# A change to a kernel

A Trainium2 kernel in raw Bass. Each change is traced through the code before it is run; then its result is given, and at the end why.

## The inputs

From the reference program:

~~~python
D_MODEL = 1024
BATCH = 1
SEQ = 128
DEPTH = 2
DEC_BATCH = 1
DEC_SEQ = 128
PAST_LEN = 128
GRID_W = 64
BLOCK = 128
WINDOW = 128
ROPE_BASE = 10000.0
A_HEADS = 8
A_KV_HEADS = 2
A_GROUP = A_HEADS // A_KV_HEADS
A_HEAD_DIM = 64
A_SCALE = A_HEAD_DIM ** -0.5
MLA_HEADS = 8
MLA_Q_RANK = 256
MLA_KV_RANK = 128
MLA_NOPE_DIM = 64
MLA_ROPE_DIM = 32
MLA_V_DIM = 64
MLA_SCALE = (MLA_NOPE_DIM + MLA_ROPE_DIM) ** -0.5
A_Q_W = A_HEADS * A_HEAD_DIM
A_KV_W = A_KV_HEADS * A_HEAD_DIM
AB_SPLITS = (A_Q_W, A_Q_W + A_KV_W, A_Q_W + 2 * A_KV_W,
             A_Q_W + 2 * A_KV_W + MLA_Q_RANK,
             A_Q_W + 2 * A_KV_W + MLA_Q_RANK + MLA_KV_RANK)
AB_IN_W = A_Q_W + 2 * A_KV_W + MLA_Q_RANK + MLA_KV_RANK + MLA_ROPE_DIM
AB_OUT_W = A_Q_W + MLA_HEADS * MLA_V_DIM
S5_WIDTH = D_MODEL
S5_GROUP_CH = 16
S5_GROUPS = S5_WIDTH // S5_GROUP_CH
S5_STATE = 64
N_EXPERTS = 64
TOP_K = 6
EXPERT_FF = 128
SHARED_FF = 128
ROUTED_SCALE = 2.5
N_EVEN = (DEPTH + 1) // 2
LN_EPS = 1e-5
~~~

The reference program's inputs, by name, type and shape:

~~~text
x_prompt: float32 [1, 128, 1024]
x_sample: float32 [1, 128, 1024]
c: float32 [1, 1024]
cache_attn_k: float32 [1, 1, 128, 2, 64]
cache_attn_v: float32 [1, 1, 128, 2, 64]
cache_mla_ckv: float32 [1, 1, 128, 128]
cache_mla_krope: float32 [1, 1, 128, 32]
state_ssm: float32 [1, 1, 2, 2, 64, 64]
c_ctx: float32 [1024]
ada_w: float32 [2, 1024, 6144]
ada_b: float32 [2, 6144]
ln_mix_g: float32 [2, 1024]
ln_mix_b: float32 [2, 1024]
ln_ffn_g: float32 [2, 1024]
ln_ffn_b: float32 [2, 1024]
w_in_ab: float32 [1, 1024, 1184]
attn_sink: float32 [1, 8]
mla_q_norm: float32 [1, 256]
mla_kv_norm: float32 [1, 128]
mla_w_uq: float32 [1, 256, 768]
mla_w_ukv: float32 [1, 128, 1024]
w_out_ab: float32 [1, 1024, 1024]
w_in_c: float32 [1, 1024, 1024]
s5_lam_re: float32 [1, 2, 64, 64]
s5_lam_im: float32 [1, 2, 64, 64]
s5_log_dt: float32 [1, 2, 64]
s5_b_re: float32 [1, 2, 64, 64, 16]
s5_b_im: float32 [1, 2, 64, 64, 16]
s5_c_re: float32 [1, 2, 64, 16, 64]
s5_c_im: float32 [1, 2, 64, 16, 64]
s5_d: float32 [1, 1024]
w_out_c: float32 [1, 1024, 2048]
router_w: float32 [2, 1024, 64]
router_bias: float32 [2, 64]
exp_w_gate: float32 [2, 64, 1024, 128]
exp_w_up: float32 [2, 64, 1024, 128]
exp_w_down: float32 [2, 64, 128, 1024]
sh_w_gate: float32 [2, 1024, 128]
sh_w_up: float32 [2, 1024, 128]
sh_w_down: float32 [2, 128, 1024]
~~~

## The kernel

This version passes the check below. Parts that the changes do not touch are left out, as marked.

~~~python
import math
from contextlib import ExitStack
import numpy as np
import concourse.bass as bass
from concourse import mybir
F32 = mybir.dt.float32
F32R = mybir.dt.float32r
U32 = mybir.dt.uint32
ALU = mybir.AluOpType
ACT = mybir.ActivationFunctionType
AX_X = mybir.AxisListType.X
P = 128
D = 1024
KD = D // P
# ... lines 15 to 34 left out
SLOT = 3 * KD * FF
SIDE = 8
# ... lines 37 to 42 left out
NAT = G5 // 4
PFW = 140
def wait(eng, sem, value):
    if not isinstance(value, int) or value > 0:
        eng.wait_ge(sem, value)
def shape_constants():
# ... lines 49 to 54 left out
    pos = np.stack([tok // GRID_W, tok % GRID_W], 1).astype(np.float32)
    def rope(width):
        quarter = width // 4
        inv = (np.float32(ROPE_BASE) ** (-np.arange(quarter, dtype=np.float32) / np.float32(quarter))).astype(np.float32)
        ang = (pos[:, :, None] * inv[None, None, :]).astype(np.float32)
        return np.stack([np.cos(ang), np.sin(ang)], 1).astype(np.float32).reshape(TOK, -1)
    table = np.concatenate([ident, rope(HD), rope(ROPE), np.tile(np.arange(NE, dtype=np.float32), (P, 1))], 1)
    return np.ascontiguousarray(np.concatenate([table, sel], 1))
def route_constants():
    out = np.zeros((P, R_W), np.float32)
    out[:, R_TRI:R_TRI + P] = np.triu(np.ones((P, P), np.float32), 1)
    out[:, R_ONE:R_ONE + P] = 1.0
    out[:, R_EV:R_EV + P] = P * np.arange(P, dtype=np.float32)[:, None] + np.arange(P, dtype=np.float32)[None] - NO_ROW
# ... lines 68 to 73 stand in the diff
    groups = lambda x: np.ascontiguousarray(x.reshape((2, 4, NAT) + x.shape[2:]))
    par = np.zeros((2, P5, 4, NAT, 4), np.float32)
    for i, name in enumerate(("s5_lam_re", "s5_lam_im")):
        par[:, :, i] = groups(a[name]).transpose(0, 3, 2, 1)
    par[:, :, 2] = groups(a["s5_log_dt"]).transpose(0, 2, 1)[:, None]
    par[0, :, 3], par[1, :, 3] = 1.0, -1.0
    state = np.asarray(inputs["state_ssm"], dtype=np.float32)[0, 0].reshape(2, 2, 4, NAT, P5)
    x0 = state.transpose(0, 4, 3, 1, 2)
    b = np.stack([groups(a["s5_b_re"]), groups(a["s5_b_im"])])
    c = np.stack([groups(a["s5_c_re"]), groups(a["s5_c_im"])])
    b0 = np.zeros((2, P5, NAT, 2, 4, 2, C5), np.float32)
    for d in range(2):
        b0[d, :, :, :, :, d, :] = b[:, d].transpose(3, 2, 0, 1, 4)
# ... lines 87 to 116 left out
    return np.concatenate(halves, axis=3)
def build(nc, t, outs):
# ... lines 119 to 121 left out
    with top:
        def sb(name, shape, dt=F32, scope=top):
            return scope.enter_context(nc.sbuf_tensor(name, shape, dt))
        layer_sems = []
        def sem(name):
            layer_sems.append(nc.alloc_semaphore(name=name))
            return layer_sems[-1]
        def lasting_sem(name):
            return nc.alloc_semaphore(name=name)
        PS = top.enter_context(nc.psum_tensor("PS", [P, 8, 512], F32))
# ... lines 132 to 134 left out
        G = sb("G", [P, 2, REQ, D])
        COL = sb("COL", [P, 4, REQ, KD])
# ... lines 137 to 141 left out
        pf_d = nc.dram_tensor("s5_power_pack", [P, NAT, PFW], F32, kind="Internal").ap()
# ... lines 143 to 162 left out
        def store(eng, out, in_):
            n_out[0] += 16
            eng.dma_start(out, in_).then_inc(s_out, 16)
        cs = sb("conditioning", [P, KD, 32])
        late_rows = G[:, 1, 0, 0:512].rearrange("p (n x) -> p n x", n=2)
        cond_ready = lasting_sem("conditioning_ready")
        ffn0_columns, mix1_columns, ffn1_columns = [lasting_sem(n + "_columns_landed") for n in ("ffn0", "mix1", "ffn1")]
        gate_landed = [[lasting_sem(f"gate_{n}{l}_landed") for n in ("mix", "ffn")] for l in range(DEPTH)]
        part_landed = [sem(f"part_slice_landed{j}") for j in range(SIDE)]
        part_bias_landed, part_used = sem("part_bias_landed"), sem("part_slices_used")
        part_ready, part_stored = sem("part_rows_ready"), sem("part_rows_stored")
        PARTS = [(0, 2), (0, 3), (0, 4), (0, 5), (1, 0), (1, 1), (1, 2), (1, 3), (1, 4), (1, 5)]
        def part_slice(sp, w, k, slot, landed):
            l, part = PARTS[w]
            view = t["ada_w"][l].rearrange("(p k) n -> p k n", k=KD)
            sp.dma_start(slot, view[:, k, part * D:(part + 1) * D]).then_inc(landed, 16)
        def part_bias(sp, w, bias, landed):
            l, part = PARTS[w]
            for r in range(REQ):
                sp.dma_start(bias[r:P:32, :], t["ada_b"][l, part * D:(part + 1) * D].rearrange("(q n) -> q n", q=4)).then_inc(landed, 16)
        def part_product(pe, bank, k, slot, col=0, first=0, last=KD - 1):
            for q in range(4):
                mm = pe.matmul(PS[32 * q:32 * q + 32, bank, col:col + 256], cs[:, k, :], slot[:, q * 256:q * 256 + 256],
                               start=(k == first), stop=(k == last), skip_group_check=True)
            return mm
        def part_rows(dve, w, rows, bank, bias, col=0):
            return dve.scalar_tensor_tensor(rows[:, :], PS[:, bank, col:col + 256], 1.0 if PARTS[w][1] in (1, 4) else 0.0, bias[:, :], ALU.add, ALU.add)
        def part_store(sp, w, rows, stored):
            for r in range(REQ):
                sp.dma_start(ada_rows[w, r].rearrange("(q n) -> q n", q=4), rows[r:P:32, :]).then_inc(stored, 16)
        def part_columns(sp, w, landed):
            s = {0: 0, 1: 1, 3: 2, 4: 3}[PARTS[w][1]]
            for r in range(REQ):
                sp.dma_start(COL[:, s, r, :], ada_rows[w, r].rearrange("(p k) -> p k", k=KD)).then_inc(landed, 16)
        def part_gate(sp, w, landed, tile=None):
# ... lines 198 to 200 left out
        class Modulate:
# ... lines 202 to 218 left out
            def scalar(self, act):
                act.wait_ge(*self.columns_ready)
                for k in range(KD):
                    if k % 4 == 0:
                        act.wait_ge(self.turned, k // 4 + 1)
                    act.activation(self.HT[:, k, 0:TOK], PS[:, k // 4, k % 4 * P:k % 4 * P + P], ACT.Identity,
                                   bias=COL[:, self.s, 0, k:k + 1], scale=COL[:, self.s + 1, 0, k:k + 1]).then_inc(self.mod[0], 1)
                act.wait_ge(self.mod[0], KD)
                act.activation(self.h[:, :, 0:TOK], self.HT[:, :, 0:TOK], ACT.Copy).then_inc(self.hi[0], 1)
# ... lines 228 to 246 left out
        class Norm:
            def __init__(self, name, l, ffn, banks, out_ready, scope, g_ap, b_ap, tmp=None, gb=None, gate=None, small=None):
# ... lines 249 to 258 left out
                self.std = sem(name + "_std")
# ... lines 260 to 265 left out
            def vector(self, dve):
# ... lines 267 to 272 left out
                def summed(r):
                    dve_step(dve, dve.scalar_tensor_tensor(self.tmp[:, r, :], X[:, r, :], ALPHA, self.tmp[:, r, :], ALU.mult, ALU.add,
                                                           accum_out=self.st[:, r, 0:1]))
                    dve.tensor_scalar(self.st[:, r, 1:2], self.st[:, r, 0:1], 1.0 / D, None, ALU.mult).then_inc(self.mean, 1)
                    dve.tensor_scalar(self.st[:, r, 2:3], self.st[:, r, 0:1], -1.0 / D, None, ALU.mult).then_inc(self.mean, 1)
                def rstd(r):
                    dve.wait_ge(self.std, r + 1)
# ... lines 280 to 296 left out
            def scalar(self, act):
                act.wait_ge(s_eps, 1)
                act_step(act, act.activation(self.rs[:, 0, 3:4], eps[:, 0:1], ACT.Sqrt))
                for r in range(REQ):
                    act.wait_ge(self.mean, 2 * r + 2)
                    act.activation(PS[:, self.banks[2 * r]:self.banks[2 * r] + 2, :].rearrange("p b n -> p (b n)"), self.tmp[:, r, :], ACT.Square,
                                   bias=self.st[:, r, 2:3], accum_out=self.mv[:, r, 0:1]).then_inc(self.var, 1)
                    act.wait_ge(self.var, r + 1)
                    act.activation(self.rs[:, r, 0:1], self.mv[:, r, 0:1], ACT.Sqrt, bias=eps[:, 0:1], scale=1.0 / D).then_inc(self.std, 1)
        class Project:
# ... lines 307 to 328 left out
            def high(self, act, b):
                act.wait_ge(self.landed[b % RING], 16 * (b // RING + 1))
                wait(act, self.mm, 2 * (b - 1))
                if b == 0 and self.half_hi:
                    act.activation(self.wh[0][:, 0:KD // 2, :], self.raw(0)[:, 0:KD // 2, :], ACT.Copy).then_inc(self.half_hi, 1)
                    act.activation(self.wh[0][:, KD // 2:, :], self.raw(0)[:, KD // 2:, :], ACT.Copy).then_inc(self.hi, 1)
                    return
                act.activation(self.wh[b % 2][:, :, :], self.raw(b), ACT.Copy).then_inc(self.hi, 1)
# ... lines 337 to 511 left out
        class S5Tables:
# ... lines 513 to 623 left out
            def more(self, dve):
# ... lines 625 to 640 left out
            def tables(self, act):
# ... lines 642 to 645 left out
                act.activation(pk[1][:, :, :, 1, :], pk[1][:, :, :, 0, :], ACT.Copy, scale=-1.0).then_inc(act_link, 1)
                links["act"] += 1
                packed = links["act"]
                act.wait_ge(self.made, self.MORE)
# ... lines 650 to 662 left out
                act.activation(pk[1][:, :, :, 0, :], pk[1][:, :, :, 1, :], ACT.Copy).then_inc(self.spill, 1)
            def gpsimd(self, pool):
# ... lines 665 to 672 left out
                pool.wait_ge(self.made, self.BASE)
# ... lines 674 to 692 left out
        def mixer0(project_in, project_out_holder):
            proj, merged = project_in.proj, project_in.merged
            ring, ring_landed = project_in.ring, project_in.ring_landed
            ckv, kcv, krc, norms, sink = project_in.ckv, project_in.kcv, project_in.krc, project_in.norms, project_in.sink
            landed = project_in.inputs_landed
            with ExitStack() as scope:
# ... lines 699 to 713 left out
                def mix0_slice(sp, k):
                    sp.dma_start(raw[k % RING][:, 0:2 * D], w_view[:, k, 0:2 * D]).then_inc(w_landed[k % RING], 16)
                with nc.Block() as block:
                    @block.sync
                    def _(sp):
# ... lines 719 to 728 left out
                        for k in range(RING, KD):
                            sp.wait_ge(w_used, k - RING + 1)
                            mix0_slice(sp, k)
                            if k == RING:
                                sp.wait_ge(b_zero, 2)
                                for r in range(REQ):
                                    sp.dma_start(bias0[r:P:32, :], t["ada_b"][0, 0:2 * D].rearrange("(q n) -> q n", q=4)).then_inc(b_landed, 16)
# ... lines 736 to 754 left out
                    def _(pe):
                        pe.wait_ge(cond_ready, 1)
                        for k in range(KD):
                            pe.wait_ge(w_landed[k % RING], 16 * (k // RING + 1))
                            for q in range(4):
                                mm = pe.matmul(PS[32 * q:32 * q + 32, 4, :], cs[:, k, :], raw[k % RING][:, q * 512:q * 512 + 512],
                                               start=(k == 0), stop=(k == KD - 1), skip_group_check=True)
                            mm.then_inc(w_used, 1)
                            if k == KD - 2:
                                pe.wait_ge(s_const, 16)
                                pe.wait_ge(s_x, 32)
                                mod.tensor(pe)
                        pe.wait_ge(rows_ready, 1)
                        for n in range(4):
                            mm = pe.matmul(PS[:, 5, n * 4 * REQ:(n + 1) * 4 * REQ], rows0[:, n * P:n * P + P], table[:, T_SEL:T_W],
                                           start=True, stop=True)
                        mm.then_inc(turned, 1)
                        pe.wait_ge(columns0, 2)
                        pr.p.tensor(pe)
                    @block.scalar
                    def _(act):
                        act.wait_ge(c_landed, 32)
                        act.wait_ge(c_zero, 1)
                        act.activation(cs[:, :, 0:REQ], craw[:, :, :].rearrange("p r k -> p k r"), ACT.Silu).then_inc(cond_ready, 1)
                        s5.scalar(act)
                        mod.scalar(act)
                        pr.p.act_between = lambda act, b: s5.tables(act) if b == 3 else None
                        pr.p.scalar(act)
                        act.wait_ge(pr.p.ready[0], pr.p.count)
                    @block.vector
                    def _(dve):
                        dve.memset(cs[:, :, :], 0.0).then_inc(c_zero, 1)
                        dve.memset(bias0[:, :], 0.0).then_inc(b_zero, 1)
                        dve.memset(project_in.bias[:, :], 0.0).then_inc(b_zero, 1)
                        dve.memset(eps[:, 0:1], LN_EPS)
                        dve.memset(eps[:, 1:2], RMS_EPS).then_inc(s_eps, 1)
                        s5.vector(dve)
                        dve.wait_ge(b_landed, 32)
                        dve.wait_ge(w_used, KD)
                        dve.tensor_tensor(rows0[:, :], PS[:, 4, :], bias0[:, :], ALU.add).then_inc(rows_ready, 1)
                        dve.wait_ge(turned, 1)
                        cols = PS[:, 5, 0:16 * REQ].rearrange("p (n s h r) -> p s r h n", n=4, s=2, h=2)
                        for s in range(2):
                            dve.tensor_scalar(COL[:, s, :, :].rearrange("p r (h n) -> p r h n", h=2), cols[:, s, :, :, :], float(s), None,
                                              ALU.add).then_inc(columns0, 1)
                        mod.vector(dve)
                        pr.p.dve_between = lambda dve, b: s5.more(dve) if b == 1 else None
                        pr.p.vector(dve)
                        dve.wait_ge(pr.p.ready[1], pr.p.count)
                    @block.gpsimd
                    def _(pool):
                        s5.gpsimd(pool)
            with ExitStack() as scope:
# ... lines 808 to 819 left out
                rms = sb("rms", [P, 3, 4], F32, scope)
                rows, bias, bias_landed = project_in.rows, project_in.bias, project_in.bias_landed
                r_used, r_ready, r_stored = part_used, part_ready, part_stored
                junk = sb("junk", [P, RQ], F32, scope)
                roped, kr_roped = sem("rope_done"), sem("mla_k_rope_done")
                a_turn, a_t = sem("a_turned"), [sem("a_turned_act"), sem("a_turned_dve")]
                sq, msq, std, rmsed = sem("rms_squares"), sem("rms_mean"), sem("rms_root"), sem("rms_done")
# ... lines 827 to 839 left out
                def part(pe, w, bank):
                    for k in range(KD):
                        pe.wait_ge(ring_landed[k], 16 * (w + 1))
                        part_product(pe, bank, k, ring[k]).then_inc(r_used, 1)
                def part_out(dve, w, bank):
                    dve.wait_ge(r_used, SIDE * (w + 1))
                    dve.wait_ge(bias_landed, 32 * (w + 1))
                    wait(dve, r_stored, 32 * w)
                    part_rows(dve, w, rows, bank, bias).then_inc(r_ready, 1)
                def part_next(sp, w):
                    for k in range(SIDE):
                        sp.wait_ge(r_used, SIDE * (w - 1) + k + 1)
                        part_slice(sp, w, k, ring[k], ring_landed[k])
                def part_away(sp, w):
                    sp.wait_ge(r_ready, w + 1)
                    part_store(sp, w, rows, r_stored)
                    if w < 2:
                        part_bias(sp, w + 1, bias, bias_landed)
                    sp.wait_ge(r_stored, 32 * (w + 1))
                    if w == 0:
                        part_gate(sp, w, gate_landed[0][0])
                    else:
                        part_columns(sp, w, ffn0_columns)
                for w, at in ((1, atA), (2, atM)):
                    at.pe_between = lambda pe, w=w: part(pe, w, 1)
                    at.pe_resume = lambda pe, w=w: pe.wait_ge(r_ready, w + 1)
# ... lines 866 to 880 left out
                def a_copy(eng, q):
                    src = PS[0:HD, q, :]
                    if q < 4:
                        dst = QT[0:HD, q // 2, q % 2 * 4:q % 2 * 4 + 4, :]
                        src = src.rearrange("p (h t) -> p h t", h=4)
                    else:
                        src = src[:, 0:3 * TOK].rearrange("p (h t) -> p h t", h=3)
                        dst = KT[0:HD, q - 4, :, :]
                    if q % 2 == 0:
                        eng.activation(dst, src, ACT.Copy).then_inc(a_t[0], 1)
                    else:
                        eng.tensor_copy(dst, src).then_inc(a_t[1], 1)
                def kv_copy(eng, i):
                    eng.wait_ge(kv_mm, i + 1)
# ... lines 895 to 897 left out
                    if i % 2 == 0:
                        eng.activation(KM[:, i // 2, hs, 0:NOPE], v[:, :, 0:NOPE], ACT.Copy)
                        eng.activation(VM[:, i // 2, hs, :], v[:, :, NOPE:], ACT.Copy).then_inc(kv_e[0], 1)
                    else:
                        eng.tensor_copy(KM[:, i // 2, hs, 0:NOPE], v[:, :, 0:NOPE])
                        eng.tensor_copy(VM[:, i // 2, hs, :], v[:, :, NOPE:]).then_inc(kv_e[1], 1)
                MB = [2, 3, 4, 5, 6, 7, 0, 1, 2, 3]
                def m_copy(eng, q):
# ... lines 906 to 908 left out
                    if q % 2 == 0:
                        eng.activation(dst, src, ACT.Copy).then_inc(m_t[0], 1)
                    else:
                        eng.tensor_copy(dst, src).then_inc(m_t[1], 1)
                with nc.Block() as block:
                    @block.sync
                    def _(sp):
                        store(sp, k_out[0, 0].rearrange("k h d -> k (h d)"), proj[:, 0, A_K:A_V])
                        store(sp, v_out[0, 0].rearrange("k h d -> k (h d)"), proj[:, 0, A_V:A_CQ])
                        store(sp, kr_out[0, 0], proj[:, 0, A_KR:W_AB])
                        part_next(sp, 1)
                        part_away(sp, 0)
                        sp.wait_ge(rmsed, 4)
                        store(sp, ckv_out[0, 0], ckv[:, 0, :])
                        part_next(sp, 2)
                        part_away(sp, 1)
                        for b in range(1, RING):
# ... lines 926 to 934 stand in the diff
                        for r in range(REQ):
                            act.activation(junk[:, 0:RQ], proj[:, r, A_CQ:A_CKV], ACT.Square, accum_out=rms[:, 0, 2 * r:2 * r + 1]).then_inc(sq, 1)
# ... lines 937 to 947 stand in the diff
                            if q == 0:
                                act.activation(cqT[:, :, :, :], PS[:, 6, :].rearrange("p (k r t) -> p k r t", k=2, r=2), ACT.Copy).then_inc(cT, 1)
                            else:
                                act.activation(ckvT[:, :, :], PS[:, 7, 0:3 * TOK].rearrange("p (s t) -> p s t", s=3), ACT.Copy).then_inc(cT, 1)
                        for i in range(4):
                            act.wait_ge(qm_mm, i + 1)
                            act.activation(QM[:, i // 2, i % 2 * 4:i % 2 * 4 + 4, :], PS[:, i, 0:4 * QK].rearrange("p (h d) -> p h d", h=4),
                                           ACT.Copy).then_inc(qm, 1)
# ... lines 956 to 959 left out
                            m_copy(act, q)
                        atM.scalar(act)
                    @block.vector
# ... lines 963 to 968 stand in the diff
                        for j, n in enumerate((RQ, RKV)):
                            dve.tensor_scalar(rms[:, 1, j:4:2], rms[:, 0, j:4:2], 1.0 / n, RMS_EPS, ALU.mult, ALU.add).then_inc(msq, 1)
                        dve.wait_ge(std, 1)
                        dve_step(dve, dve.reciprocal(rms[:, 0, :], rms[:, 2, :]))
                        dve.wait_ge(landed, 7 * 16)
                        for r in range(REQ):
                            dve.scalar_tensor_tensor(cq[:, r, :], proj[:, r, A_CQ:A_CKV], rms[:, 0, 2 * r:2 * r + 1], norms[:, 0:RQ],
                                                     ALU.mult, ALU.mult).then_inc(rmsed, 1)
                            dve.scalar_tensor_tensor(ckv[:, r, :], proj[:, r, A_CKV:A_KR], rms[:, 0, 2 * r + 1:2 * r + 2], norms[:, RQ:],
                                                     ALU.mult, ALU.mult).then_inc(rmsed, 1)
                        dve.wait_ge(kr_roped, 1)
# ... lines 980 to 988 stand in the diff
                        for i in (1, 3, 5):
                            kv_copy(dve, i)
                        for q in range(1, 10, 2):
# ... lines 992 to 995 left out
                    @block.tensor
                    def _(pe):
                        part(pe, 0, 7)
                        pe.wait_ge(landed, 7 * 16)
                        pe.wait_ge(roped, 1)
                        for q in range(4):
# ... lines 1002 to 1004 left out
                            mm.then_inc(a_turn, 1)
                        for g in range(KV):
# ... lines 1007 to 1009 left out
                            mm.then_inc(a_turn, 1)
# ... lines 1011 to 1052 left out
        class In0:
            def __init__(self, scope):
# ... lines 1055 to 1063 left out
                side = sb("part_slices", [P, SIDE - 2, D], F32, scope)
                self.ring = [side[:, j, :] for j in range(SIDE - 2)] + [G[:, 1, r, :] for r in range(REQ)]
                self.ring_landed = part_landed
                self.bias = sb("part_bias", [P, 256], F32, scope)
                self.rows = sb("part_rows", [P, 256], F32, scope)
                self.bias_landed = part_bias_landed
            def alloc(self, scope):
                pass
        class EarlyParts:
            def __init__(self, in0, scope):
# ... lines 1074 to 1091 stand in the diff
                sp.wait_ge(part_stored, 32 * 4)
                for n in range(2):
                    sp.wait_ge(part_ready, 5 + n)
                    part_store(sp, 4 + n, late_rows[:, n, :], part_stored)
            def first(self, pe):
                for k in range(KD):
# ... lines 1098 to 1129 stand in the diff
            first_own = len(layer_sems)
            with ExitStack() as outer:
                in0 = In0(outer)
                wi = ab_width()
                def evac_in(eng, b, r):
                    src = PS[:, (2 * b + r) % 8, 0:wi]
                    dst = in0.proj[:, r, b * wi:(b + 1) * wi]
                    return eng.activation(dst, src, ACT.Copy) if r == 0 else eng.tensor_copy(dst, src)
# ... lines 1138 to 1144 left out
                with ExitStack() as scope:
# ... lines 1146 to 1150 left out
                    parts = EarlyParts(in0, scope)
                    w_out.dve_between = lambda dve, b: parts.vector(dve) if b == 0 else None
                    w_out.pe_before = lambda pe, b: pe.wait_ge(part_ready, 4) if b == 2 else None
                    norm = Norm("ln_mix0", 0, 0, [4, 5, 6, 7], lambda e, r: e.wait_ge(w_out.mm, 8), scope, t["ln_mix_g"][0:1, :], t["ln_mix_b"][0:1, :],
                                tmp=in0.merged)
                    with nc.Block() as block:
                        @block.sync
                        def _(sp):
                            parts.load(sp)
                            norm.sync(sp)
                            for j in range(RING):
                                sp.wait_ge(w_out.lo, j + 1)
                                moes[0].load_weights(sp, 0, j)
                            parts.store(sp)
                        @block.tensor
                        def _(pe):
                            turn.tensor(pe)
                            parts.first(pe)
                            pe.wait_ge(turn.lo, 4)
                            w_out.tensor(pe)
                            parts.rest(pe)
                        @block.scalar
                        def _(act):
                            turn.scalar(act)
# ... lines 1175 to 1183 stand in the diff
                            w_out.vector(dve)
                            norm.vector(dve)
            nc.clear_and_free_semaphores(layer_sems[first_own:])
# ... lines 1187 to 1200 left out
        class SideParts:
# ... lines 1202 to 1207 left out
            def first(self, sp):
# ... lines 1209 to 1211 left out
                sp.wait_ge(part_ready, W_SIDE + 1)
# ... lines 1213 to 1215 left out
            def traffic(self, act, i):
                for m in (2 * i, 2 * i + 1):
                    if 0 <= m < N_SIDE * SIDE - RING:
                        act.wait_ge(part_used, SIDE * W_SIDE + m + 1)
                        self.load(act, m + RING)
                if i % 4 == 2 and i // 4 + 1 < N_SIDE:
                    act.wait_ge(part_ready, W_SIDE + i)
                    part_bias(act, W_SIDE + i // 4 + 1, self.bias, part_bias_landed)
                if i % 4 == 0 and 0 < i <= 4 * N_SIDE:
                    act.wait_ge(part_ready, W_SIDE + 1 + i)
                    part_store(act, W_SIDE + i // 4 - 1, self.rows, part_stored)
                if i % 4 == 1 and 4 < i <= 4 * N_SIDE + 1:
                    w = W_SIDE + i // 4 - 1
                    part = PARTS[w][1]
# ... lines 1230 to 1234 left out
            def cleared(self, dve):
                dve.memset(self.bias[:, :], 0.0).then_inc(part_ready, 1)
            def vector(self, dve, i):
# ... lines 1238 to 1241 left out
                dve.wait_ge(part_used, SIDE * W_SIDE + 2 * i)
                if chunk == 0:
                    dve.wait_ge(part_bias_landed, 32 * (4 + n + 1))
                    dve.wait_ge(part_stored, 32 * w)
                    part_rows(dve, w, self.rows, 2, self.bias, 256).then_inc(part_ready, 1)
                else:
                    dve.wait_ge(part_ready, W_SIDE + i)
                    dve.tensor_tensor(self.rows[:, :], PS[:, 2, 256:512], self.rows[:, :], ALU.add).then_inc(part_ready, 1)
            def tensor(self, pe, i):
                if i >= 4 * N_SIDE:
                    return
                pe.wait_ge(part_ready, W_SIDE + 1 + i)
                for m in (2 * i, 2 * i + 1):
                    n, y = divmod(m, SIDE)
                    pe.wait_ge(part_landed[y % RING], 16 * SIDE // RING * n + 16 * (RING_PARTS + y // RING + 1))
                    part_product(pe, 2, y, self.ring[:, y % RING, :], 256, 2 * i % SIDE, 2 * i % SIDE + 1).then_inc(part_used, 1)
# ... lines 1258 to 1263 stand in the diff
                self.TM = at(0, 512)
                self.FT = [at(512 + 1024 * i, 1024) for i in range(2)]
                self.EX = [at(2560 + 512 * u, 512) for u in range(2)]
                self.EI = [at(3584 + 192 * b, 192) for b in range(2)]
# ... lines 1268 to 1288 stand in the diff
            def traffic(self, act, i):
                a, m = i - 1, self.pair(i - 1)
                if 0 <= a < NAT - 2:
                    act.wait_ge(self.e_built, 2 * a + 2)
                    self.load_e(act, a + 2)
                if i == self.FIRST_F - 1:
                    act.wait_ge(self.e_stored[1], 16 * (self.PAIRED // 2))
                    self.load_f(act, 0)
                    self.load_b(act, 0)
# ... lines 1298 to 1306 stand in the diff
            def piece(self, i):
                return i - 1 if 0 <= i - 1 < NAT else None
            def turn(self, pe, i, n):
# ... lines 1310 to 1315 left out
            def away(self, act, i, n):
# ... lines 1317 to 1323 left out
                act.activation(out[:, 2 * h:2 * h + 2, u, :], self.turn_at(h).rearrange("p (q x) -> p q x", q=2), ACT.Copy).then_inc(self.e_out, 1)
# ... lines 1325 to 1342 left out
            def into_state(self, dve, a, u):
# ... lines 1344 to 1354 left out
                wait(dve, self.e_built, 2 * a + u)
                dve.tensor_tensor(grid(out), B[u], R[0], ALU.mult)
                dve_step(dve, dve.tensor_tensor(grid(self.TM), B[1 - u], R[1], ALU.mult))
# ... lines 1358 to 1364 stand in the diff
                C = [x.unsqueeze(2).to_broadcast(shape) for x in C]
                L = [x.unsqueeze(3).to_broadcast(shape) for x in L]
                out = self.FT[m % 2][:, 512 * h:512 * h + 512]
# ... lines 1368 to 1376 stand in the diff
                    qi = cp[:, 388:396].rearrange("p (i q) -> p i q", i=2).unsqueeze(3).to_broadcast([P, 2, 4, 32])
                    dve.tensor_tensor(e0, b0, qr, ALU.mult)
# ... lines 1379 to 1385 stand in the diff
                dve_step(dve, dve.tensor_tensor(self.TM.rearrange("p (q s c) -> p q s c", q=4, s=CH), C[1], L[1], ALU.mult))
                dve.tensor_tensor(out, out, self.TM, ALU.add).then_inc(self.f_built, 1)
            def vector(self, dve, i, half):
# ... lines 1389 to 1404 left out
        class Taps:
# ... lines 1406 to 1409 left out
            def gpsimd(self, pool):
                pool.memset(self.centre, 0.0).then_inc(self.centre_made, 1)
                pool.dma_start(self.skip, t["s5_dd"]).then_inc(self.landed, 16)
                pool.wait_ge(self.centre_made, 1)
                for q in range(4):
                    pool.dma_start(self.centre[32 * q:32 * q + C5, :], taps[32 * q + C5:32 * q + 2 * C5, 0, :, :]).then_inc(self.landed, 16)
                pool.wait_ge(self.landed, 80)
                pool.tensor_tensor(self.centre, self.centre, self.skip, ALU.add).then_inc(self.centre_made, 1)
                pool.wait_ge(self.centre_made, 2)
                middle = taps[:, CH - 1, :, :]
                pool.tensor_tensor(middle, middle, self.centre.rearrange("p (a c) -> p a c", c=C5), ALU.add).then_inc(self.centre_made, 1)
                pool.wait_ge(self.centre_made, 3)
                rows = taps[:, :, :, :].rearrange("p s a c -> p s (a c)")
                for q in range(4):
                    kt = kt_d[q].rearrange("t c x -> c t x")
                    pool.dma_start(kt[:, 0:CH, :], rows[32 * q:32 * q + C5, :, :]).then_inc(self.stored, 16)
                    pool.dma_start(kt[:, CH:2 * CH - 1, :], rows[32 * q + C5:32 * q + 2 * C5, 1:CH, :]).then_inc(self.stored, 16)
        class Channels:
# ... lines 1428 to 1438 left out
            def scalar(self, act):
                act.wait_ge(*self.columns_ready)
                for k in range(KD):
                    if k % 4 == 0:
                        act.wait_ge(self.turned, k // 4 + 1)
                    act.activation(self.HT[:, k, 0:TOK], PS[:, k // 4, k % 4 * P:k % 4 * P + P], ACT.Identity,
                                   bias=COL[:, self.s, 0, k:k + 1], scale=COL[:, self.s + 1, 0, k:k + 1]).then_inc(self.mod[0], 1)
# ... lines 1446 to 1452 left out
        class SparseMoe:
# ... lines 1454 to 1465 left out
            def load_up(self, sp, tile, source, landed):
                sp.dma_start(tile[:, 0:2 * D], source).then_inc(landed, 16)
            def load_down(self, sp, tile, source, landed):
                sp.dma_start(tile[:, 2 * D:3 * D], source).then_inc(landed, 16)
# ... lines 1470 to 1477 left out
            def run(self, prefetch, final):
# ... lines 1479 to 1481 left out
                with ExitStack() as scope:
                    ring = raw + [sb(f"{n}tile{q}", [P, SLOT], F32, scope) for q in range(8 if l else 4)]
# ... lines 1484 to 1543 left out
                    with nc.Block() as block:
                        @block.sync
                        def _(sp):
                            sp.dma_start(rw, t["router_w"][l].rearrange("(p k) e -> p k e", k=KD)).then_inc(s["router_landed"], 16)
                            sp.dma_start(rb, t["router_bias"][l:l + 1, :].partition_broadcast(P)).then_inc(s["router_landed"], 16)
                            for a, k in enumerate(("sh_w_gate", "sh_w_up")):
                                sp.dma_start(shared[:, a * D:(a + 1) * D], t[k][l].rearrange("(p k) f -> p (k f)", k=KD)).then_inc(s["shared_up_landed"], 16)
# ... lines 1551 to 1588 left out
                        def _(pool):
                            for r in range(REQ):
                                pool.wait_ge(s["x_back"], 2 * r + 2)
                                pool.tensor_tensor(xl[:, r, :, :], xf[:, r, :, :], xh[:, r, :, :].bitcast(F32), ALU.subtract).then_inc(s["x_low"], 1)
                            pool.wait_ge(s["shared_act"], 1)
                            pool.tensor_tensor(shid, ssg, sup, ALU.mult).then_inc(s["shared_hid"], 1)
                            pool.wait_ge(s["extra_ready"], 3)
                            pair_rows = t["exp_gate_up"].rearrange("l e p x -> (l e p) x")
                            down_rows = t["exp_w_down"].rearrange("l e p x -> (l e p) x")
                            def rows(i, q, at, table, landed):
                                j = 4 * (order[i] - self.BASE) + q
                                pool.indirect_dma_start(tile(i, q)[:, at], None, table, bass.IndirectOffsetOnAxis(ap=rows_at[:, j:j + 1], axis=0),
                                                        bounds_check=DEPTH * NE * P - 1, oob_is_err=False).then_inc(landed[self.earlier(i) % 2], 16)
                            for i in range(steps):
                                if not self.extra(i):
                                    continue
                                pool.wait_ge(s["up"], i - before + 1)
                                for q in range(4):
                                    rows(i, q, slice(0, 2 * D), pair_rows, self.extra_up_landed)
                                pool.wait_ge(s["y"], 2 * (i - before + 1))
                                for q in range(4):
                                    rows(i, q, slice(2 * D, 3 * D), down_rows, self.extra_down_landed)
                        @block.scalar
                        def _(act):
# ... lines 1613 to 1662 left out
                        def _(dve):
# ... lines 1664 to 1758 left out
                        def _(pe):
# ... lines 1760 to 1831 left out
                            for i in range(steps):
# ... lines 1833 to 1864 left out
                                if i == 0:
# ... lines 1866 to 1872 left out
                                    pe.matmul(PS[:, 1, 208:256], route[0:NE, R_EV:R_EV + P], Rm[:, 0, :], start=True, stop=True,
                                              skip_group_check=True).then_inc(s["extra_mm"], 1)
# ... lines 1875 to 1914 left out
        def run_layer1():
            with ExitStack() as scope:
# ... lines 1917 to 1976 left out
                def evac(eng, b, r):
                    src = PS[:, (2 * b + r) % 8, 0:256].rearrange("p (a c) -> p c a", c=C5)
                    dst = u_rows[:, r, 256 * b:256 * b + 256].rearrange("p (c a) -> p c a", c=C5)
                    if b == 0 and r == 0:
                        eng.wait_ge(mod.lo, 2)
# ... lines 1982 to 1989 left out
                with nc.Block() as block:
                    @block.sync
                    def _(sp):
# ... lines 1993 to 1998 left out
                        def rows(b):
# ... lines 2000 to 2036 left out
                    def _(pe):
# ... lines 2038 to 2105 left out
                    def _(act):
# ... lines 2107 to 2152 left out
                    def _(pool):
                        inside_taps.gpsimd(pool)
                    @block.vector
                    def _(dve):
# ... lines 2157 to 2233 left out
_INS = ['x_prompt', 'x_sample', 'c', 'cache_attn_k', 'cache_attn_v', 'cache_mla_ckv', 'cache_mla_krope', 'state_ssm', 'c_ctx',
        'ada_w', 'ada_b', 'ln_mix_g', 'ln_mix_b', 'ln_ffn_g', 'ln_ffn_b', 'w_in_ab', 'attn_sink', 'mla_q_norm', 'mla_kv_norm',
# ... lines 2236 to 2239 left out
def kernel(**inputs):
    import concourse.bacc as bacc
    from concourse.bass_utils import run_bass_kernel_spmd
    nc = bacc.Bacc("TRN2", target_bir_lowering=False, num_devices=1)
    arrays, aps = {}, {}
# ... lines 2245 to 2250 stand in the diff
        a = np.ascontiguousarray(value)
        arrays[f"in_{name}"] = a
        aps[name] = nc.dram_tensor(f"in_{name}", a.shape, mybir.dt.from_np(a.dtype), kind="ExternalInput").ap()
# ... lines 2254 to 2258 left out
~~~

## The check

Each version is built for the chip and then run in the instruction-level simulator with its race detector on. The run must end, and the outputs must be finite and agree with the reference within bounds. A version can fail by a data race, a semaphore race, a deadlock, NaN or inf, wrong values, a read of memory that it has not written, or a refusal by the build. The simulator fills memory that was never written with NaN and refuses most reads of bytes that still belong to an earlier tile. The race detector takes semaphore waits and drains, with what follows from them, as order. Queue order serves between TensorE's matmuls and transposes, except in the row-tile case below; on another engine it does not order a compute instruction's write after an earlier compute instruction's read, whatever the distance. It also counts as data races, when nothing orders them, two engines on one PSUM bank and 32-partition quadrant, reads included; two matmuls from different row tiles of one tiling mode into one bank and quadrant; and two Pool instructions in which different Q7 cores both read or both write the same 16 partitions, the cores being counted from each operand's start partition. A wait on an engine's compute instruction covers its earlier compute instructions. Most reads of SBUF or PSUM bytes last written under another tensor's name are refused, padding included.

## Change 1, to the kernel above

~~~diff
--- before.py
+++ after.py
@@ -68,6 +68,11 @@
     out[:, R_IO:R_IO + SLOTS] = np.arange(SLOTS, dtype=np.float32)
     out[:, R_J:R_J + N_EXTRA] = np.arange(N_EXTRA, dtype=np.float32)
     out[:, R_TH:R_W] = SLOTS * np.arange(1, 8, dtype=np.float32)
+    return out
+def pick_constants():
+    out = np.zeros((8, P + 256), np.float32)
+    out[0:4, 0:P] = np.repeat(np.eye(4, dtype=np.float32), P // 4, axis=1)
+    out[4, :] = 1.0
     return out
 def s5_layouts(inputs):
     a = {name: np.asarray(inputs[name], dtype=np.float32)[0] for name in _INS if name.startswith("s5_")}
@@ -926,9 +931,12 @@
                             project_out_holder.load(sp, b)
                         sp.wait_ge(kv_mm, 6)
                         project_out_holder.load(sp, 0)
+                        sp.wait_ge(r_ready, 3)
+                        part_store(sp, 2, rows, r_stored)
+                        part_bias(sp, 3, bias, bias_landed)
                         part_next(sp, 3)
-                        part_away(sp, 2)
-                        part_bias(sp, 3, bias, bias_landed)
+                        sp.wait_ge(r_stored, 32 * 3)
+                        part_columns(sp, 2, ffn0_columns)
                         sp.wait_ge(s_out, n_out[0])
                     @block.scalar
                     def _(act):
@@ -937,11 +945,11 @@
                             act.wait_ge(sq, 2 * r + 1)
                             act.activation(junk[:, 0:RKV], proj[:, r, A_CKV:A_KR], ACT.Square, accum_out=rms[:, 0, 2 * r + 1:2 * r + 2]).then_inc(sq, 1)
                             act.wait_ge(sq, 2 * r + 2)
-                        act.wait_ge(msq, 2)
-                        act.activation(rms[:, 2, :], rms[:, 1, :], ACT.Sqrt).then_inc(std, 1)
                         for q in (0, 2, 4):
                             act.wait_ge(a_turn, q + 1)
                             a_copy(act, q)
+                        act.wait_ge(msq, 2)
+                        act.activation(rms[:, 2, :], rms[:, 1, :], ACT.Sqrt).then_inc(std, 1)
                         atA.scalar(act)
                         for q in range(2):
                             act.wait_ge(c_turn, q + 1)
@@ -963,6 +971,9 @@
                     def _(dve):
                         rotate(dve, proj[:, 1, 0:A_V].rearrange("p (h d) -> p h d", d=HD), H + KV, HD // 4, table[:, T_RA:T_RM]).then_inc(roped, 1)
                         part_out(dve, 0, 7)
+                        for q in (1, 3, 5):
+                            dve.wait_ge(a_turn, q + 1)
+                            a_copy(dve, q)
                         dve.wait_ge(roped, 1)
                         rotate(dve, proj[:, 1, A_KR:W_AB].unsqueeze(1), 1, ROPE // 4, table[:, T_RM:T_IO]).then_inc(kr_roped, 1)
                         dve.wait_ge(sq, 4)
@@ -980,9 +991,6 @@
                         for s in range(3):
                             src = krc[:, :] if s == 2 else proj[:, s, A_KR:W_AB]
                             dve.tensor_copy(KM[:, s, :, NOPE:], src.unsqueeze(1).to_broadcast([P, H, ROPE])).then_inc(kfill, 1)
-                        for q in (1, 3, 5):
-                            dve.wait_ge(a_turn, q + 1)
-                            a_copy(dve, q)
                         atA.vector(dve)
                         dve.wait_ge(qm, 4)
                         rotate(dve, QM[:, 1, :, NOPE:], H, ROPE // 4, table[:, T_RM:T_IO]).then_inc(qroped, 1)
@@ -1074,18 +1082,20 @@
                 self.in0 = in0
                 more = sb("part_more_slices", [P, SIDE - REQ, D], F32, scope)
                 self.more = [more[:, j, :] for j in range(SIDE - REQ)] + [in0.proj[:, r, 0:D] for r in range(REQ)]
-                self.bias = sb("part_late_bias", [P, 2, 256], F32, scope)
-                self.zeroed, self.landed, self.bias_landed = sem("part_late_bias_zeroed"), sem("part_more_landed"), sem("part_late_bias_landed")
-                self.copied, self.raised = sem("part_rows_copied"), sem("part_bias_raised")
+                self.bias = sb("part_late_bias", [8, 2, 256], F32, scope)
+                self.pick = sb("part_bias_pick", [8, P], F32, scope)
+                self.landed, self.bias_landed, self.made = sem("part_more_landed"), sem("part_late_bias_landed"), sem("part_late_rows_made")
             def load(self, sp):
                 for k in range(SIDE):
-                    part_slice(sp, 5, k, self.more[k], self.landed)
-                sp.wait_ge(self.zeroed, 2)
+                    part_slice(sp, 4, k, self.more[k], self.landed)
+                sp.dma_start(self.pick[:, :], t["pick"][:, 0:P]).then_inc(self.bias_landed, 16)
                 for n in range(2):
-                    part_bias(sp, 4 + n, self.bias[:, n, :], self.bias_landed)
+                    l, part = PARTS[4 + n]
+                    sp.dma_start(self.bias[0:4, n, :], t["ada_b"][l, part * D:(part + 1) * D].rearrange("(q n) -> q n", q=4)).then_inc(self.bias_landed, 16)
+                    sp.dma_start(self.bias[4:8, n, :], t["pick"][4:8, P:P + 256]).then_inc(self.bias_landed, 16)
                 for k in range(SIDE):
                     sp.wait_ge(part_used, SIDE * 3 + k + 1)
-                    part_slice(sp, 4, k, self.in0.ring[k], part_landed[k])
+                    part_slice(sp, 5, k, self.in0.ring[k], part_landed[k])
             def store(self, sp):
                 sp.wait_ge(part_ready, 4)
                 part_store(sp, 3, self.in0.rows, part_stored)
@@ -1098,32 +1108,27 @@
                     pe.wait_ge(part_landed[k], 16 * 4)
                     part_product(pe, 7, k, self.in0.ring[k]).then_inc(part_used, 1)
             def rest(self, pe):
-                for k in range(KD):
-                    pe.wait_ge(part_landed[k], 16 * 5)
-                    part_product(pe, 0, k, self.in0.ring[k]).then_inc(part_used, 1)
-                pe.wait_ge(self.landed, 16 * SIDE)
-                for k in range(KD):
-                    part_product(pe, 1, k, self.more[k]).then_inc(part_used, 1)
+                pe.wait_ge(self.bias_landed, 16 * 5)
+                for n in range(2):
+                    if n == 0:
+                        pe.wait_ge(self.landed, 16 * SIDE)
+                    rows = 5 if PARTS[4 + n][1] in (1, 4) else 4
+                    for k in range(KD):
+                        if n:
+                            pe.wait_ge(part_landed[k], 16 * 5)
+                        part_product(pe, n, k, (self.in0.ring if n else self.more)[k], last=KD).then_inc(part_used, 1)
+                    pe.matmul(PS[:, n, 0:256], self.pick[0:rows, :], self.bias[0:rows, n, :], start=False, stop=True,
+                              skip_group_check=True).then_inc(self.made, 1)
             def vector(self, dve):
                 dve.wait_ge(part_used, SIDE * 4)
                 dve.wait_ge(part_bias_landed, 32 * 4)
                 dve.wait_ge(part_stored, 32 * 3)
                 part_rows(dve, 3, self.in0.rows, 7, self.in0.bias).then_inc(part_ready, 1)
             def scalar(self, act):
+                act.wait_ge(part_ready, 4)
+                act.wait_ge(self.made, 2)
                 for n in range(2):
-                    act.wait_ge(part_used, SIDE * (5 + n))
-                    act.activation(late_rows[:, n, :], PS[:, n, 0:256], ACT.Copy).then_inc(self.copied, 1)
-            def gpsimd(self, pool):
-                for n in range(2):
-                    pool.memset(self.bias[:, n, :], 0.0).then_inc(self.zeroed, 1)
-                pool.wait_ge(self.bias_landed, 64)
-                pool.tensor_scalar(self.bias[:, 1, :], self.bias[:, 1, :], 1.0, None, ALU.add).then_inc(self.raised, 1)
-                pool.wait_ge(part_ready, 4)
-                for n in range(2):
-                    pool.wait_ge(self.copied, n + 1)
-                    if n:
-                        pool.wait_ge(self.raised, 1)
-                    pool.tensor_tensor(late_rows[:, n, :], late_rows[:, n, :], self.bias[:, n, :], ALU.add).then_inc(part_ready, 1)
+                    act.activation(late_rows[:, n, :], PS[:, n, 0:256], ACT.Copy).then_inc(part_ready, 1)
         def ab_width():
             return W_AB // 4
         def run_layer0():
@@ -1175,9 +1180,6 @@
                             w_out.scalar(act)
                             norm.scalar(act)
                             parts.scalar(act)
-                        @block.gpsimd
-                        def _(pool):
-                            parts.gpsimd(pool)
                         @block.vector
                         def _(dve):
                             turn.vector(dve)
@@ -1258,6 +1260,7 @@
         class S5Build:
             FIRST_F = 11
             PAIRED = FIRST_F - 2
+            DOUBLE = 7
             def __init__(self, scope, spare):
                 mem = G[:, :, :, :].rearrange("p a r d -> p (a r d)")
                 at = lambda a, n: mem[:, a:a + n]
@@ -1268,21 +1271,30 @@
                 self.ET = [spare[:, 0:1024], spare[:, 1024:2048]]
                 self.B0, self.E0, self.CP = spare[:, 1024:1280], spare[:, 1280:1536], spare[:, 1536:1792 + PFW]
                 self.taps = taps
+                self.CP2, self.B02 = at(2560, 256 + PFW), at(2560 + 256 + PFW, 256)
                 pair = lambda n: [sem(f"s5_{n}{i}") for i in range(2)]
                 self.e_in, self.e_built, self.e_turned, self.e_out = pair("e_inputs"), sem("s5_e_built"), sem("s5_e_turned"), sem("s5_e_out")
                 self.e_stored = pair("e_stored")
                 self.f_in, self.b_in, self.f_built, self.f_stored = sem("s5_f_inputs"), sem("s5_b0_landed"), sem("s5_f_built"), pair("f_stored")
+                self.f_in2, self.b_in2 = sem("s5_f_inputs_second"), sem("s5_b0_landed_second")
                 self.e0_step, self.k_mm, self.k_out = sem("s5_e0_step"), sem("s5_taps_multiplied"), sem("s5_taps_out")
             def pair(self, i):
                 return i - self.FIRST_F if 0 <= i - self.FIRST_F < NAT else None
             def load_e(self, eng, a):
                 eng.dma_start(self.EI[a % 2][:, 0:64], rows_d[:, a, :]).then_inc(self.e_in[a % 2], 16)
                 eng.dma_start(self.EI[a % 2][:, 64:192], t["s5_bn"][:, a, :]).then_inc(self.e_in[a % 2], 16)
+            def second(self, m):
+                return m >= self.DOUBLE and (m - self.DOUBLE) % 2 == 0
             def load_f(self, eng, m):
-                eng.dma_start(self.CP[:, 0:256], t["s5_c"][:, m, :]).then_inc(self.f_in, 16)
-                eng.dma_start(self.CP[:, 256:], pf_d[:, m, :]).then_inc(self.f_in, 16)
+                cp, landed = (self.CP2, self.f_in2) if self.second(m) else (self.CP, self.f_in)
+                eng.dma_start(cp[:, 0:256], t["s5_c"][:, m, :]).then_inc(landed, 16)
+                eng.dma_start(cp[:, 256:], pf_d[:, m, :]).then_inc(landed, 16)
             def load_b(self, eng, m):
-                eng.dma_start(self.B0, t["s5_b0"][:, m, :]).then_inc(self.b_in, 16)
+                b0, landed = (self.B02, self.b_in2) if self.second(m) else (self.B0, self.b_in)
+                eng.dma_start(b0, t["s5_b0"][:, m, :]).then_inc(landed, 16)
+            def inputs(self, m):
+                same = sum(1 for x in range(m + 1) if self.second(x) == self.second(m))
+                return (self.CP2, self.B02, self.f_in2, self.b_in2, same) if self.second(m) else (self.CP, self.B0, self.f_in, self.b_in, same)
             def first(self, sp):
                 for a in range(2):
                     self.load_e(sp, a)
@@ -1298,9 +1310,12 @@
                 if m is not None:
                     act.wait_ge(self.f_built, 2 * m + 2)
                     act.dma_start(f_d[:, m, :], self.FT[m % 2]).then_inc(self.f_stored[m % 2], 16)
-                    if m + 1 < NAT:
+                    if m + 1 < self.DOUBLE:
                         self.load_f(act, m + 1)
                         self.load_b(act, m + 1)
+                    if self.DOUBLE <= m + 2 < NAT:
+                        self.load_f(act, m + 2)
+                        self.load_b(act, m + 2)
             ROUNDS = ((0, 1), (0, 0), (1, 0), (1, 1))
             def turn_at(self, h):
                 return PS[:, 3, 0:256] if h else PS[:, 2, 256:512]
@@ -1358,7 +1373,7 @@
                 dve.tensor_tensor(out, out, self.TM, ALU.add if u else ALU.subtract).then_inc(self.e_built, 1)
             def from_state(self, dve, f):
                 m, h = divmod(f, 2)
-                cp = self.CP
+                cp, b0_of, f_in, b_in, same = self.inputs(m)
                 C = [cp[:, 128 * o + 64 * h:128 * o + 64 * h + 64].rearrange("p (q c) -> p q c", q=4) for o in range(2)]
                 L = [cp[:, 256 + 64 * o + 32 * h:256 + 64 * o + 32 * h + 32].rearrange("p (q s) -> p q s", q=4) for o in range(2)]
                 shape = [P, 4, CH, C5]
@@ -1368,9 +1383,9 @@
                 wait(dve, self.f_built, f)
                 wait(dve, self.e_built, min(2 * (m + self.FIRST_F) + h + 1, 2 * NAT))
                 if h:
-                    dve.wait_ge(self.b_in, 16 * (m + 1))
+                    dve.wait_ge(b_in, 16 * same)
                     wait(dve, self.k_mm, m)
-                    b0 = self.B0.rearrange("p (i q x) -> p i q x", i=2, q=4)
+                    b0 = b0_of.rearrange("p (i q x) -> p i q x", i=2, q=4)
                     e0 = self.E0.rearrange("p (i q x) -> p i q x", i=2, q=4)
                     tm = self.TM[:, 0:256].rearrange("p (i q x) -> p i q x", i=2, q=4)
                     qr = cp[:, 384:388].unsqueeze(1).unsqueeze(3).to_broadcast([P, 2, 4, 32])
@@ -1379,7 +1394,7 @@
                     dve_step(dve, dve.tensor_tensor(tm, b0[:, ::-1, :, :], qi, ALU.mult))
                     dve_step(dve, dve.tensor_tensor(self.E0, self.E0, self.TM[:, 0:256], ALU.add))
                 else:
-                    dve.wait_ge(self.f_in, 32 * (m + 1))
+                    dve.wait_ge(f_in, 32 * same)
                     wait(dve, self.f_stored[m % 2], 16 * (m // 2))
                     wait(dve, self.k_mm, m - 1)
                 dve.tensor_tensor(out.rearrange("p (q s c) -> p q s c", q=4, s=CH), C[0], L[0], ALU.mult)
@@ -2245,6 +2260,7 @@
     given = {name: inputs[name] for name in _INS if not name.startswith("s5_")}
     given["table"] = shape_constants()
     given["route"] = route_constants()
+    given["pick"] = pick_constants()
     given["exp_gate_up"] = gate_up_rows(inputs)
     given.update(s5_layouts(inputs))
     for name, value in given.items():
~~~

### Trace

1. Hunks in order.
- `route_constants` still returns `out`. `pick_constants` is new: an (8, 384) float32 array.
- Mixer block, sync: rows store 2, bias load 3, ring refill 3 and columns 2 are reordered.
- ACT: `std` moves after three `a_copy` calls.
- DVE: `a_copy` 1, 3, 5 move ahead of the second rotate, out of their place after `kfill`.
- `EarlyParts`: `bias` becomes [8,2,256] and `pick` [8,128] is new. Parts 4 and 5 swap sources. Banks 0 and 1 gain a bias matmul, `made` is new, and the Pool work goes.
- `S5Build`: `CP2` and `B02` sit in G, with `f_in2`, `b_in2` and two-ahead loads.
- `given["pick"]` is added.

2. Sync reorder. `sp.wait_ge(r_ready, 3)` comes from `part_out(2)`, which itself waits `r_used` 24, `bias_landed` 96 and `r_stored` 64. All three are met by `part_next(2)`, `part_away(1)` and the bias load inside it. No later sync instruction is needed, so there is no cycle. May bias 3 overwrite `bias` while it is read? `r_ready` 3 is the increment of the instruction that reads it, so the overwrite comes after. Bias loads are 0, 1, 2, 3, making 128, and `EarlyParts.vector` waits `32 * 4`. `part_next(3)` waits `r_used` 17 to 24. Columns wait 96 on `r_stored`, which is stores 0, 1 and 2 complete. `part_rows(3)` overwrites `rows` only after `part_stored` 96. Closed.

3. ACT move. The waits on `a_turn` 1, 3, 5 need PE turns, which visibly need `landed` and `roped`. `roped` is DVE's first work. ACT now delays `std`, which DVE needs only after its own three copies. Can DVE block ACT? DVE's new copies wait `a_turn` 2, 4, 6, again PE only, and `part_out(0, 7)` needs PE part 0 and a landed bias. The four q turns are followed by the KV turns in the printed loop heads. Their bodies are left out, but nothing printed between them waits for `std` or `rmsed`. No cycle appears.

4. Data of the moved copies. They read banks 1, 3, 5 and write QT and KT, while ACT reads 0, 2, 4, so the banks are distinct. Each read waits its own turn's increment. The rotate of `proj[:, 1, A_KR:W_AB]` writes columns that the copies do not read. Did a wait on `a_t[1]` formerly cover `kfill`? It did by order, and now it does not. `kfill` carries its own increments; the PE lines that should wait on it are left out, so this remains a small unknown.

5. Values of the new bias matmul. `np.repeat(eye(4), 32, axis=1)` gives row q ones over partitions 32q to 32q+31. `pick.T @ bias` therefore puts bias row q on quadrant q, which matches `part_product`. Row 4 of `pick` is ones over all 384 columns, and bias row 4 is loaded from `t["pick"][4:8, P:P + 256]`, ones again. `PARTS[4]` = (1,0) takes 4 rows; `PARTS[5]` = (1,1) takes 5, adding 1. The former code raised `bias[:, 1, :]`, the same part. Rows 5 to 7 are never read. The non-request partitions now hold bias, but `part_store` reads only `r:P:32`, r below 2.

6. Bytes written before reading. Pick is one DMA, and for each n there are two: five DMAs, 80, against `16 * 5`. Shapes are [8,128], [4,256] and [4,256], all matching. `given["pick"]` makes the DRAM input like `route`. The matmul operands start at partition 0, are fp32 in SBUF, and the output is 256 columns of one bank: legal.

7. PSUM accumulation. For k=0, each of four 32-partition products has `start=True`. The Trainium skill's PSUM page says such a matmul clears bits over the bank on the quadrants it writes, and that any matmul write sets bits per quadrant and column. After k=7, bits for columns 0 to 255 are set on all four quadrants, so the final `start=False` matmul adds everywhere. `last=KD` merely leaves `stop` false until it. Is there a row-tile clash? The products use all 128 rows and the bias matmul 4 or 5 rows from row 0. That is not two different row tiles of one tiling mode, and TensorE queue order serves. Closed.

8. Swapped sources. n=0 reads `more` after `landed` 128, eight slices of part 4. n=1 reads the ring after `part_landed[k]` 80, the fifth load, part 5. Refill k waits `part_used` 25+k, supplied by `first`. `part_used` ends at 24+8+16 = 48, which is `SIDE * W_SIDE` if W_SIDE is 6 as PARTS suggests. Banks 0 and 1 keep their parts, and PE still reaches them only after `w_out.tensor`.

9. Is `late_rows` written while still a ring slot? `late_rows` is `G[:, 1, 0, 0:512]` and ring slot 6 is `G[:, 1, 0, :]`, now read by part 5. A copy after part 4 alone would destroy it. But `act.wait_ge(self.made, 2)` precedes both copies, and that increment follows every part 5 matmul in PE order. Closed by that line. It also orders ACT's reads of both banks after PE.

10. `part_ready`: DVE makes 4, ACT waits 4, then ACT makes 5 and 6; `store` waits 4, then 5 and 6. No mixed increments. The removed Pool block's `zeroed`, `copied` and `raised` have no remaining waits. New SBUF is 2048+512 bytes per partition against 2048, a small growth.

11. `S5Build` loads, with NAT 16 (64 groups over 4). `second` is true for 7, 9, 11, 13, 15. Traffic with m=0 loads 1; m=4 loads 5; m=5 loads 6 into `CP` and 7 into `CP2`; m=6 loads 8; m=13 loads 15; m=14 loads none. Each piece is loaded once. Reuse: 8 replaces 6 after `f_built` 14, and 9 replaces 7 after 16, so `act.wait_ge(self.f_built, 2 * m + 2)` puts the last DVE reader first. `load_b` follows the same rule.

12. Counts. For m=6 `same` is 7, so `f_in` 224. For m=8 it is 8, so 256. For m=7 it is 1 on `f_in2`, so 32. For m=15 it is 5, so 160. Each semaphore has only one piece in flight, since the next same-buffer load follows the previous piece's completion; the full multiples are therefore sound under the DMA page's warning on shared semaphores. Piece 6 and piece 7 in flight together use different semaphores.

13. Where is `CP2`? `at(2560, 396)` is 2560 to 2956 and `B02` 2956 to 3212, inside `EX[0]` (2560 to 3072) and `EX[1]` (3072 to 3584). Is EX still live? The first write is traffic at i=17 (m=5). `f_built` 12 puts DVE past piece 5, made at step 16, and thus past E piece 15 if that is built at step 15. PE turns piece 15 at `piece(16)` = 15, and ACT's `away` of step 16 copies its result from PSUM before traffic 17 in natural order. The waits inside `away` and the loop that calls both are left out. A copy of a turn's result must wait for that turn, though, which puts the EX read before the DMA issue.

14. Other regions: `FT` ends at 2560 and `EI` begins at 3584, so neither touches `CP2` or `B02`. All is under the name G. `E0` keeps its place, and `wait(dve, self.k_mm, m)` still guards it.

15. Weighing: no fault follows from the printed lines. The riskiest new accesses are `late_rows` over ring slot 6, closed by `act.wait_ge(self.made, 2)`, and `CP2` over EX, which rests on the step order around i=16 and 17. If something fails, a data race on EX or a lost cover of `kfill` would be the likeliest form. The forecast is a pass.

Verdict before the run: it passes the check (chance of passing: 84 in 100).

### Result

The version passed the check. It also gave the right result on a Trainium2 chip.

## Why change 1 passed

A near version failed with a data race:

~~~text
RaceCondition: Single-core race (core 0)
WRITE(G) without proper synchronization with prior op READ(G) which is PE instruction #849, but this WRITE is only synchronized with PE instructions through #824.
Prior Instruction I-1786 :  PE Matmult wait:S[part_slice_landed6]>=80 out=[dt.float32@PS_set+512:[[4096, 32], [1, 256]]] in=[dt.float32@G_set+2048:[[4096, 128], [1, 256]], dt.float32@conditioning_set+192:[[256, 128], [1, 32]]] start_tensor_calc=False stop_tensor_calc=False tile_size=(128, 32) tile_position=(0, 0) 
[cut]
~~~

From that version to this one:

~~~diff
--- before.py
+++ after.py
@@ -1127,6 +1127,6 @@
             def scalar(self, act):
                 act.wait_ge(part_ready, 4)
+                act.wait_ge(self.made, 2)
                 for n in range(2):
-                    act.wait_ge(self.made, n + 1)
                     act.activation(late_rows[:, n, :], PS[:, n, 0:256], ACT.Copy).then_inc(part_ready, 1)
         def ab_width():
@@ -1314,9 +1314,7 @@
                         self.load_f(act, m + 1)
                         self.load_b(act, m + 1)
-                    ahead = (self.DOUBLE, self.DOUBLE + 1) if m + 2 == self.DOUBLE + 1 else (m + 2,) if m + 2 > self.DOUBLE else ()
-                    for x in ahead:
-                        if x < NAT:
-                            self.load_f(act, x)
-                            self.load_b(act, x)
+                    if self.DOUBLE <= m + 2 < NAT:
+                        self.load_f(act, m + 2)
+                        self.load_b(act, m + 2)
             ROUNDS = ((0, 1), (0, 0), (1, 0), (1, 1))
             def turn_at(self, h):
~~~

The place where this could most easily have broken is `late_rows`. It is `G[:, 1, 0, 0:512]`, and the ring's slot 6 is `G[:, 1, 0, :]`. After the swap that slot holds a slice of part 5, which PE reads in the `n` = 1 pass of `rest`. ACT's copy for `n` = 0 therefore writes bytes that PE still needs, unless part 5's products from slot 6 (`k` = 6) are done. `act.wait_ge(self.made, 2)` before both copies keeps it right: the second `made` increment sits on the last bias matmul, after all the products, and the race checker takes a wait on an engine's compute instruction as covering its earlier compute instructions.

The near version had `act.wait_ge(self.made, n + 1)` inside the loop. Its first copy followed only part 4's bias matmul. The message fits: a WRITE of G is ordered with PE only through #824, while #849 is a Matmult waiting `part_slice_landed6` >= 80, reading G at element 2048 of its row, where slot 6 begins, and writing `PS_set+512`, quadrant 0 of bank 1. The printed part of the message does not name the writer, but the 256 elements read from 2048 are those of `late_rows[:, 0, :]`, and #849 is the 25th matmul after #824, as `k` = 6, quadrant 0 of part 5 is after part 4's bias matmul; so the writer is ACT's first copy.

The near diff's other hunk drops a special `ahead` list; the message names nothing of it.

The trace in hindsight. The forecast was right. Step 9 decided it: it found the overlap of `late_rows` with ring slot 6 and closed it by `act.wait_ge(self.made, 2)`. The near run's message confirms that risk.

Recounted without a false value: bias 128 and 80, `part_used` 48, `same` for pieces 6, 7, 8 and 15, `CP2` at 2560 to 2956 and `B02` to 3212.

Step 4 left the lost cover of `kfill` open and step 13 the `EX` reuse; both rested on left-out lines, and the pass settles them for the simulator. Step 8's W_SIDE and step 3's view of the PE order also rested on unprinted lines. The chip run gave the right result.

To carry over. When two passes swap their source buffers and an output row shares memory with one of those sources, check that the first write to the output waits for the last matmul reading the shared slot, not merely for the pass that produced that row.
